# A change to a kernel

A Trainium2 kernel in Tile. Each change is traced through the code before it is run; then its result is given, and at the end why.

## The inputs

From the reference program:

~~~python
D_MODEL = 1024
BATCH = 1
SEQ = 2048
DEPTH = 1
GRID_W = 64
MIX_WIDTH = 2 * D_MODEL
HG_WIDTH = MIX_WIDTH // 2
HG_HEAD_DIM = 128
HG_HEADS = HG_WIDTH // HG_HEAD_DIM
HG_CHUNK = 32
NA_WIDTH = MIX_WIDTH - HG_WIDTH
NA_HEAD_DIM = 64
NA_HEADS = NA_WIDTH // NA_HEAD_DIM
NA_ROWS_MAX = 8
NA_KC = 16
NA_SPAN = 2 * NA_KC
IN_COLS = 5 * HG_WIDTH + 4 * NA_WIDTH
ADA_COLS = 3 * D_MODEL
DEEPNORM_ALPHA = (2 * DEPTH) ** 0.25
DEEPNORM_BETA = (8 * DEPTH) ** -0.25
LN_EPS = 1e-5
RMS_EPS = 1e-6
kernel_name = "hymba_hgrn2_natten_deepnorm_encoder"
_drawn_inputs = setup_inputs
def setup_inputs(seed: int = 0) -> dict:
    key = jax.random.key(seed)
    ks = jax.random.split(key, 12)
    f32 = jnp.float32
    x = jax.random.normal(ks[0], (BATCH, SEQ, D_MODEL), f32)
    c = jax.random.normal(ks[1], (BATCH, D_MODEL), f32)
    ada_w = jax.random.normal(ks[2], (DEPTH, D_MODEL, ADA_COLS), f32) * D_MODEL ** -0.5
    ada_b = jax.random.normal(ks[3], (DEPTH, ADA_COLS), f32) * 0.02
    w_in = jax.random.normal(ks[4], (DEPTH, D_MODEL, IN_COLS), f32) * D_MODEL ** -0.5
    lb_logits = jax.random.normal(ks[5], (2, DEPTH, HG_WIDTH), f32)
    hg_norm_g = 1.0 + 0.02 * jax.random.normal(ks[6], (DEPTH, HG_HEAD_DIM), f32)
    rpb = jax.random.normal(ks[7], (DEPTH, NA_HEADS, 2 * NA_ROWS_MAX - 1, 2 * NA_KC - 1), f32) * 0.1
    w_out = jax.random.normal(ks[8], (DEPTH, MIX_WIDTH, D_MODEL), f32) * (MIX_WIDTH ** -0.5 * DEEPNORM_BETA)
    ln_g = 1.0 + 0.02 * jax.random.normal(ks[9], (DEPTH, D_MODEL), f32)
    ln_b = 0.02 * jax.random.normal(ks[10], (DEPTH, D_MODEL), f32)
    return {"x": x, "c": c, "ada_w": ada_w, "ada_b": ada_b, "w_in": w_in, "lb_logits": lb_logits,
            "hg_norm_g": hg_norm_g, "rpb": rpb, "w_out": w_out, "ln_g": ln_g, "ln_b": ln_b}
def setup_inputs(seed=0):
    import zlib
    import numpy as np
    out = dict(_drawn_inputs(seed))
    spreads = {}
    factors = {'ada_b': 4.584, 'hg_norm_g': 68.912, 'rpb': 62.222, 'ln_g': 22.032, 'ln_b': 23.242}
    for name, (base, spread) in spreads.items():
        noise = np.random.default_rng([zlib.crc32(name.encode()), seed]).standard_normal(out[name].shape)
        drawn = base * np.exp(spread * noise) if base else spread * noise
        out[name] = __import__('jax').numpy.asarray(drawn.astype(out[name].dtype))
    for name, factor in factors.items():
        out[name] = (out[name] * factor).astype(out[name].dtype)
    return out
~~~

## The kernel

This version passes the check below. Parts that the changes do not touch are left out, as marked.

~~~python
import math
from contextlib import ExitStack, contextmanager
from itertools import chain
import concourse.bass as bass
import concourse.tile as tile
from concourse import mybir
from concourse.masks import make_identity
from concourse._compat import with_exitstack
F32 = mybir.dt.float32
F32R = mybir.dt.float32r
U32 = mybir.dt.uint32
AF = mybir.ActivationFunctionType
# ... lines 13 to 16 left out
P = 128
KT = D // P
HALF = 1024
GRP = 512
NHEAD = 8
NPAIR = 8
GW = 64
# ... lines 24 to 27 left out
PRI = 1500
RMS_EPS = 1e-6
KS = (0, 8, 24, 32)
# ... lines 31 to 33 left out
def body(ctx: ExitStack, tc: tile.TileContext, t):
    nc = tc.nc
    dve, act, pool, pe = nc.vector, nc.scalar, nc.gpsimd, nc.tensor
    dma = nc.sync.dma_start
    x, out = t["x"], t["out"]
    cp = ctx.enter_context(tc.tile_pool(name="cp", bufs=1))
# ... lines 40 to 42 left out
    wp = main.enter_context(tc.tile_pool(name="wp", bufs=2))
    sh = main.enter_context(tc.tile_pool(name="sh", bufs=2))
    cur = {}
    @contextmanager
    def psum_phase(name, psb, pmap={}):
        with tc.tile_pool(name="p" + name, bufs=1, space=PSUM, reuse_waits="tile") as q:
            cur.update(psum=q, ps=psb, map=pmap)
            yield
    @contextmanager
    def phase(name, bufs, smap={}):
        with tc.tile_pool(name=name, bufs=1, reuse_waits="tile") as p:
            cur.update(pool=p, bufs=bufs, smap=smap)
            yield
    def dram(name, shape, dt=F32):
        if name in t:
            return t[name]
        return nc.dram_tensor(name, shape, dt, kind="Internal").ap()
    yq = [dram(f"yq{i}", (16, P, 512)) for i in range(4)]
    part_d = dram("part_d", (12, P, 512))
    gate_d = dram("gate_d", (8, P))
    c_d = dram("c_d", (D,))
    hs = [dram(f"hs{k}", (P, 2, HALF)) for k in range(KT)]
    op_d = [dram(f"op{i}", (P, HALF)) for i in range(NHEAD)]
# ... lines 66 to 72 stand in the diff
    tedge = dram("tedge", (NPAIR, 3, 16, 15, 2, 32))
    tint = dram("tint", (NPAIR, 3, 16, 22, 2, 32))
    cnt = [0]
    def nm(s):
        cnt[0] += 1
        return f"{s}_{cnt[0]}"
    def tl(tag, dt=F32, shape=None):
        if tag in cur["smap"]:
            tag = cur["smap"][tag]
            return sh.tile([P, 512], dt, tag=tag, name=nm(tag), bufs=SH[tag])
        return cur["pool"].tile([P, 512] if shape is None else shape, dt, tag=tag, name=nm(tag), bufs=cur["bufs"].get(tag, 1))
    def y_store(i, tok, yv, dma=dma):
        at = yq[i // 4][tok // P:tok // P + 4, :, i % 4 * P:(i % 4 + 1) * P]
        dma(at.rearrange("a p b -> p a b"), yv.rearrange("p (a b) -> p a b", b=P))
    def short(dt=F32):
        return tl("s", dt)
    def ps(tag="mx"):
        if tag == "pj":
            return pp.tile([P, 512], F32, tag=tag, name=nm("pj"))
# ... lines 92 to 108 left out
    def pinned(ins):
        return tc.keep_in_program_order(ins)
# ... lines 111 to 114 left out
        act.activation(r, c8, AF.Exp, scale=-1.0)
# ... lines 116 to 122 left out
            pc = ps("pt")
# ... lines 124 to 129 left out
        for s, (dst, bias) in enumerate(((shift, adab), (scale1, adab1))):
# ... lines 131 to 141 left out
    def gate_sum(m):
        at = adab[:, 16 + m:17 + m]
        for i, dst in enumerate((gsum[:, m:m + 1], gatec[:, m:m + 1])):
            w = mod[m][i]
            pinned(dve.tensor_tensor_reduce(w, w, mod["h"][i], scale=1.0, scalar=at, op0=ALU.mult, op1=ALU.add, accum_out=dst))
            at = dst
# ... lines 148 to 155 left out
        act.activation(dst, l, AF.Exp, scale=-0.5)
# ... lines 157 to 160 left out
    def x_load(g, rows=range(4)):
        xs = []
        for i in rows:
            xt = [tl("x"), tl("x")]
            r0 = g * GRP + i * P
            for a in range(2):
                dma(xt[a], x[r0:r0 + P, a * 512:(a + 1) * 512])
            xs.append(xt)
        return xs
    def x_stat(mv, xs, i, pin=lambda x: x):
        st = cp.tile([P, 2, 6], F32, tag="bnst", name=nm("bnst"), bufs=4)
        for a in range(2):
            pin(dve.bn_stats(st[:, a, :], xs[i][a]))
        dve.bn_aggr(mv[:, i, :], st)
    def x_rates(mv):
        r = cp.tile([P, 4], F32, tag="xr", name=nm("xr"), bufs=2)
        rstd_of(r, mv[:, :, 1])
        b = cp.tile([P, 4], F32, tag="xb", name=nm("xb"), bufs=2)
        dve.scalar_tensor_tensor(b, mv[:, :, 0], -1.0, r, op0=ALU.mult, op1=ALU.mult)
        return mv, r, b
    def x_mv():
        return cp.tile([P, 4, 2], F32, tag="xmv", name=nm("xmv"), bufs=2)
    def x_stats(xs, pin=lambda x: x):
# ... lines 184 to 187 left out
    def x_scale(xs, how, a, on_act=2, rows=range(4), pin=lambda x: x):
        mv, r, b = how
        for i in rows:
            if i < on_act:
                pin(act.activation(xs[i][a], xs[i][a], AF.Identity, scale=r[:, i:i + 1], bias=b[:, i:i + 1]))
            else:
                dve.tensor_scalar(xs[i][a], xs[i][a], mv[:, i, 0:1], r[:, i:i + 1], op0=ALU.subtract, op1=ALU.mult)
    def h_turn(xs, k):
        pt = ps("pt")
# ... lines 197 to 199 left out
    def h_high(pt, k, hi, early=False):
        tmp = short()
        act.activation(tmp, pt, AF.Identity, scale=scale1[:, k:k + 1], bias=shift[:, k:k + 1])
# ... lines 203 to 209 left out
        dve.tensor_tensor(lo, tmp, hi, op=ALU.subtract)
# ... lines 211 to 216 left out
    def load_split(src, nb, alloc=None, pri=PRI, raws=None):
        his, los = [], []
        with tc.high_priority(offset=pri):
            for i in range(nb):
                raw = raws() if raws else wp.tile([P, 512], F32, tag="wraw", name=nm("wr"), bufs=WR)
# ... lines 222 to 237 left out
    def vproj(src, dst, half, feed=None, fine=False):
        his, los = feed.take(4) if feed else load_split(lambda i: src[:, i * 512:(i + 1) * 512], 4)
        for t2 in range(2):
            pzs = [ps("pj"), ps("pj")]
            for k in range(KT):
# ... lines 243 to 249 left out
                if k % 2:
                    if fine and k == KT - 1:
                        yield None
                    if k == KT - 1:
                        for tp, pz in enumerate(pzs):
                            v = tl("vo")
                            with tc.high_priority(offset=PRI):
# ... lines 257 to 259 left out
                                r0 = half * HALF + (t2 * 2 + tp) * 256
# ... lines 261 to 269 left out
        pinned(dve.tensor_tensor(lbt, lg, lg, op=ALU.subtract))
# ... lines 271 to 278 left out
    def hgrn_init():
# ... lines 280 to 286 left out
        for u in range(NHEAD):
            sfb.append(p.tile([P, P], F32, tag=f"sfb{u}", name=f"sfb{u}"))
    def sigmoid(e):
        dve.tensor_scalar_min(e, e, ECAP)
        act.activation(e, e, AF.Ln, bias=1.0)
        act.activation(e, e, AF.Exp, scale=-1.0)
    def rms_out(u, g, o_sb, sg, tok, rest=False):
# ... lines 294 to 306 left out
        act.activation(r, pss, AF.Ln, scale=1.0 / 128.0, bias=eps_rms)
        act.activation(r, r, AF.Exp, scale=-0.5)
        dve.tensor_mul(r, r, o_sb)
        yv = tl("t")
        dve.tensor_tensor(yv, r, sg, op=ALU.mult)
# ... lines 312 to 315 left out
    KUS = 0.68
    def hgrn_dense(u, half, bygroup=False, reload=None, feed=None):
        st = {"e": {}, "q": {}, "v": {}, "sg": {}}
# ... lines 319 to 362 left out
    HTOT = 2 * len(HCOL) * KT * KUS
    def hgrn(u, half, st, tail):
# ... lines 365 to 370 left out
        def rates(d, g):
            col = d * 8 + u
            e = zs[d, g]
            dve.tensor_scalar_min(e, e, ECAP)
            L = tl("g")
            act.activation(L, e, AF.Ln, bias=1.0)
            c = tl("c")
            act.activation(c, e, AF.Ln, scale=lbt[:, col:col + 1], bias=1.0)
            r = tl("g")
            act.activation(r, L, AF.Exp, scale=-1.0, bias=l1m[:, col:col + 1])
            dve.tensor_tensor(e, e, r, op=ALU.mult)
            for b in range(4):
                lo, hi = b * P, (b + 1) * P
                if d == 0:
                    sl = slice(lo, hi)
                else:
                    sl = slice(hi - 1, lo - 1 if lo else None, -1)
                dve.tensor_tensor_scan(c[:, sl], c[:, sl], L[:, sl], 0.0, op0=ALU.add, op1=ALU.subtract)
            return c, e
# ... lines 390 to 415 left out
            pu = ps("pu")
# ... lines 417 to 505 left out
        for g in range(2):
            first = u + half + g == 0
# ... lines 508 to 523 left out
            pu = updates(ke0, v)
            if first:
# ... lines 526 to 528 left out
                pu = held
# ... lines 530 to 533 left out
            pu = updates(ke1, v)
# ... lines 535 to 551 left out
        for _ in tail:
# ... lines 553 to 555 left out
    def hgrn_tail(u, half, sgs, ubs, decs, qibs, os_, decb_all):
        R = None
# ... lines 558 to 563 left out
        for g in (1, 0):
            po = os_[g]
            pend = []
            for b in range(3, -1, -1):
# ... lines 568 to 577 left out
                R = rn
# ... lines 579 to 597 left out
        if half == 1:
# ... lines 599 to 601 left out
            for g in range(2):
                tk = slice(g * 512, (g + 1) * 512)
                qh, ql = tl("cl", F32R), tl("cl", F32R)
                o1, sg = (tl("de" if u == 7 and g else "cl") for _ in range(2))
# ... lines 606 to 615 left out
    def bias_fill():
        bigt = tl("big", shape=[P, 448])
        pool.memset(bigt, BIG)
        rows = tint.rearrange("a j q r h k -> (a j q) (r h k)").rearrange("(x y) m -> y x m", y=P)
        src = bigt.rearrange("p (o m) -> p o m", o=1).to_broadcast([P, 3, 448])
        pinned(dma(rows[:, :, 0:448], src))
        pinned(dma(rows[:, :, 960:1408], src))
    def bias_rows():
        rp = cp.tile([120, 62], F32, name="rp")
        for hh in range(2):
            src = t["rpb"][0, hh * 15, 0:1]
            pinned(dma(rp[:, hh * 31:hh * 31 + 31], bass.AP(src.tensor, src.offset, [[930, 8], [31, 15], [1, 31]])))
        return rp
    def bias_tables(rp):
        nbt = tl("nb", shape=[P, 3072])
        pool.memset(nbt, BIG)
        def put(j, i0, i1, kc0, dk, s0, ds):
# ... lines 633 to 635 left out
            src = bass.AP(rp.tensor, rp[:, s0:s0 + 1].offset, [list(rp.ap[0]), [ds, n], [31, 2], [1, 16]])
# ... lines 637 to 643 left out
    def bias_pair(p):
        src = nb_d[p * 15:(p + 1) * 15].rearrange("r (q m) -> r q m", m=64)
# ... lines 646 to 651 left out
    def load_bias(p, j, kind, pin=lambda x: x):
# ... lines 653 to 666 left out
    pbuf, pb_i = [], [0]
# ... lines 668 to 683 left out
        with tc.high_priority(offset=PRI):
# ... lines 685 to 687 left out
    NCOL = (("q", 5120), ("k", 6144), ("g", 8192))
    NCOL0 = (("k", 6144), ("q", 5120), ("g", 8192))
    def evac(pt):
        raw = tl("raw")
        with tc.high_priority(offset=PRI):
            act.activation(raw, pt, AF.Copy)
        return raw
    class Feed:
        def __init__(self, cts):
            self.cts, self.raws, self.tiles = cts, [], []
        def load(self, n):
            while len(self.raws) < min(n, len(self.cts)):
                wv = t["w_in"][self.cts[len(self.raws)]]
                with tc.high_priority(offset=PRI):
                    self.raws.append([])
                    for i in range(2):
                        raw = wp.tile([P, 512], F32, tag="wraw", name=nm("wr"), bufs=WR)
                        dma(raw, wv[:, i * 512:(i + 1) * 512])
                        self.raws[-1].append(raw)
        def split(self, n):
            self.load(n)
            while len(self.tiles) < min(n, len(self.cts)):
                self.tiles.append(([], []))
                for raw in self.raws[len(self.tiles) - 1]:
                    hi = wp.tile([P, 512], F32R, tag="whi", name=nm("wh"), bufs=4)
                    lo = wp.tile([P, 512], F32R, tag="wlo", name=nm("wl"), bufs=4)
                    tc.keep_in_program_order(act.activation(hi, raw, AF.Copy))
                    dve.tensor_tensor(lo, raw, hi, op=ALU.subtract)
                    for x, y in zip(self.tiles[-1], (hi, lo)):
                        x.append(y)
    class Chunks:
        def __init__(self, srcs):
            self.srcs, self.raws, self.tiles, self.taken, self.due = srcs, [], [], 0, []
        def load(self, n):
            while len(self.raws) < min(n, len(self.srcs)):
                with tc.high_priority(offset=PRI):
                    raw = wp.tile([P, 512], F32, tag="wraw", name=nm("wr"), bufs=WR)
                    dma(raw, self.srcs[len(self.raws)])
                    self.raws.append(raw)
        def split(self, ahead=WR):
            n = len(self.tiles)
            if n == len(self.srcs):
                return
            raw = self.raws[n]
            hi = wp.tile([P, 512], F32R, tag="whi", name=nm("wh"), bufs=4)
            lo = wp.tile([P, 512], F32R, tag="wlo", name=nm("wl"), bufs=4)
            pinned(act.activation(hi, raw, AF.Copy))
            dve.tensor_tensor(lo, raw, hi, op=ALU.subtract)
            self.tiles.append((hi, lo))
            self.load(n + 1 + ahead)
        def free(self, lag=2):
            self.due.append(lag)
        def tick(self):
            self.due = [n - 1 for n in self.due]
            while self.due and self.due[0] <= 0:
                self.due.pop(0)
                self.split()
        def take(self, n):
            self.taken += n
            return Part(self, self.taken - n, 0), Part(self, self.taken - n, 1)
    class Part:
        def __init__(self, feed, at, s):
            self.feed, self.at, self.s = feed, at, s
        def __getitem__(self, i):
            return self.feed.tiles[self.at + i][self.s]
# ... lines 753 to 786 left out
        return (yield from hgrn_dense(0, 0, feed=feed))
    def natten_stream(p, half, feed=None, bygroup=False, early=None):
        raws = {n: [None, None] for n, _ in NCOL}
# ... lines 790 to 812 left out
    VLEN = 8 * 2.9
    def vstream(*pairs):
        for p2 in pairs:
            for _ in vproj(t["w_v"][p2], nv_d[p2], 1):
                yield 2.9
    TILE = ((0, 11), (4, 15), (12, 15), (20, 12))
    KIND = ("top", "mid", "mid", "bot")
    KBASE = (0, 4)
    KPIECE = (((0, 8, 0, 0), (8, 12, 1, 0)), ((0, 8, "k0", 0), (8, 12, "k1", 0), (12, 16, 0, 0), (16, 20, 0, 256), (20, 28, 1, 0)))
    KC, KW = (0, 8, 24, 40), (24, 32, 32, 24)
    def crows(R, j):
        return 5 if j in (0, 3) and TILE[R][1] == 15 else 4
    VROWS = ([[(j, 0, c) for j in range(4)] for c in range(3)],
             [[(1, 1, 0), (2, 1, 0), (0, 1, 0), (3, 1, 0)], [(1, 1, 1), (2, 1, 1), (0, 1, 1), (3, 1, 1)], [(1, 1, 2), (2, 1, 2), (0, 1, 2), (3, 1, 2)],
              [(1, 1, 3), (2, 1, 3), (0, 2, 0), (3, 2, 0)], [(1, 3, 0), (2, 3, 0), (0, 3, 0), (3, 3, 0)], [(1, 3, 1), (2, 3, 1), (0, 3, 1), (3, 3, 1)],
              [(1, 3, 2), (2, 3, 2), (0, 3, 2), (3, 3, 2)], [(0, 2, 1), (3, 2, 1), (0, 2, 2), (3, 2, 2)]])
    keysets = []
    class Prep:
# ... lines 831 to 854 stand in the diff
            keep = pinned if raw is self.bk.get("q") or self.keep else lambda x: x
            keep(act.activation(av[0:64], rv[0:64], AF.Copy))
            keep(act.activation(bv[64:128], rv[64:128], AF.Copy))
            dve.tensor_tensor(av[64:128], rv[0:64], av[0:64], op=ALU.subtract)
            dve.tensor_tensor(bv[0:64], rv[64:128], bv[64:128], op=ALU.subtract)
            self.Q[R] = (a, b)
# ... lines 861 to 866 stand in the diff
            keys = keysets[self.p % len(keysets)]
            keep = pinned if src in self.bk or self.keep else lambda x: x
            for z, x, y in (("KA", top, bot), ("KB", bot, top)):
                z = keys[z]
                keep(act.activation(z[x, o], raw[x], AF.Copy))
                (pinned if self.first and i < 3 else lambda x: x)(nc.gpsimd.dma_start(z[y, o].bitcast(F32), z[x, o].bitcast(F32)))
                dve.tensor_tensor(keys["KL"][x, o], raw[x], z[x, o], op=ALU.subtract)
        def v(self, c, tag=None):
            vt = tl(tag or ("V2" if c > 4 else "V"))
            for i, (j, R, e) in enumerate(VROWS[self.half][c]):
                row, n = (TILE[R][0] + e * crows(R, j), crows(R, j))
                n = min(n, TILE[R][0] + TILE[R][1] - row) if j in (0, 3) else n
                src = nv_d[self.p // 2][row * GW + KC[j], self.p % 2 * P:self.p % 2 * P + 1]
                ins = dma(vt[0:n * KW[j], i * P:(i + 1) * P], bass.AP(src.tensor, src.offset, [[GW * 256, n], [256, KW[j]], [1, P]]))
                if self.p == 7 and c in (5, 6):
                    pinned(ins)
                self.V[row, j, n] = vt[0:n * KW[j], i * P:(i + 1) * P]
        def gate(self, R):
            raw = self.src("g", R)
            sg = tl("sg")
            keep = pinned if raw is self.bk.get("g") or self.keep else lambda x: x
# ... lines 888 to 891 left out
        def piece(self, n, g):
# ... lines 893 to 901 left out
        def table(self, kind, j):
# ... lines 903 to 906 left out
    class Natten:
        def __init__(self, st):
            self.st, self.p, self.half = st, st.p, st.half
            self.r_base = KBASE[self.half]
            self.po, self.left = {}, {}
            self.order = [(R, j) for R in ((1, 2, 3) if self.half else (0,)) for j in range(4)]
        def scores(self, R, j):
            k0, nr = TILE[R]
            bt = self.st.table(KIND[R], j)
            kw = KW[j]
            nk, b0 = nr * kw, KC[j] - KS[j]
            scs = [ps("sc"), ps("sc")]
            qs = [z[:, j * P:(j + 1) * P] for z in self.st.Q[R]]
            keys = keysets[self.p % len(keysets)]
# ... lines 921 to 960 left out
        def turned(self, R, j, ss):
# ... lines 962 to 964 left out
            for hh, s in enumerate(ss):
                ptp = ps("pt")
                for c in range(nch):
                    pe.transpose(ptp[0:cw, c * P:(c + 1) * P], s[:, c * cw:(c + 1) * cw], ident)
                pt = tl("pt")
# ... lines 970 to 976 left out
        def sums(self, R, j, pts):
# ... lines 978 to 980 left out
            k0, nr = TILE[R]
            cr = crows(R, j)
            nch = -(-nr // cr)
            for c in range(nch):
                n = min(cr, nr - c * cr) if j in (0, 3) else cr
                v = self.st.V[k0 + c * cr, j, n]
                for hh in range(2):
                    hs_ = slice(hh * 64, hh * 64 + 64)
# ... lines 989 to 991 left out
            if self.left[R] == 0:
                yv = tl("yv")
                y4 = yv.rearrange("p (r j c) -> p j r c", j=4, c=16)
                o4 = self.po[R].rearrange("p (j r c) -> p j r c", j=4, c=16)[:, :, ::-1, :]
                s4 = self.st.sg[R].rearrange("p (r j c) -> p j r c", j=4, c=16)
                with tc.high_priority(offset=PRI):
                    for j in range(4):
                        dve.tensor_tensor(y4[:, j], o4[:, j], s4[:, j], op=ALU.mult)
                y_store(8 + self.p, R * 512, yv, nc.gpsimd.dma_start if self.half else dma)
    def prep_now(st):
        if st.p == 7:
            return {1: [(st.k, 3), (st.gate, 1)], 2: [(st.k, 4), (st.v, 7)], 4: [(st.table, "bot", 0), (st.gate, 2), (st.v, 5)], 5: [(st.q, 3), (st.v, 6)],
                    6: [(st.table, "bot", 1)], 7: [(st.table, "bot", 3)], 8: [(st.gate, 3)]}
# ... lines 1005 to 1016 stand in the diff
            now, later = prep_now(st), prep_next(nxt) if nxt else {}
        else:
            now, later = {0: [(st.table, "top", 3)]}, first_next(nxt) if nxt else {}
        extra = extra or {}
        for i, (R, j) in enumerate(n.order):
            pipe.append([n, R, j, n.scores(R, j)])
            if st.half and j == 2 and (R < 3 or nxt):
                alone(*((st, R + 1) if R < 3 else (nxt, 1)))
            if i % 2 and len(pipe) > 2:
                for _ in range(2):
                    m, r, c, pts = pipe.pop(0)
                    m.sums(r, c, pts)
            yield 1
            turn(pipe, 2)
            yield 1
            for f, *a in now.get(i, []) + later.get(i, []) + extra.get(i, []):
                f(*a)
        if finish:
            m, r, c, pts = pipe.pop(0)
            m.sums(r, c, pts)
            yield 1
            turn(pipe, 1)
            yield 1
            m, r, c, pts = pipe.pop(0)
            m.sums(r, c, pts)
    def turn(pipe, n):
        if len(pipe) >= n:
            m, r, j, ss = pipe[-n]
            pipe[-n][3] = m.turned(r, j, ss)
    SH = {"e": 8, "q": 4, "vt": 4, "gt": 2, "sg": 4, "bk": 4}
    HPS = ({"tr": 1, "pu": 1, "pa": 1, "pb": 1, "po": 2}, {"ss": "po", "pc": "po"})
# ... lines 1048 to 1059 stand in the diff
        dma(adab, t["ada_b"])
        ws = [([], []) for _ in NCOL0]
        wraw = [[tl("raw"), tl("raw")] for _ in NCOL0]
        feed = Chunks(first_srcs())
        def w_load(a):
            for i in range(3):
                dma(wraw[i][a], t["w_in"][NCOL0[i][1] // P][:, a * 512:(a + 1) * 512])
        def w_split(i, a):
            hi, lo = tl(f"w{i}", F32R), tl("w2l" if i == 2 else f"w{i}", F32R)
            act.activation(hi, wraw[i][a], AF.Copy)
            dve.tensor_tensor(lo, wraw[i][a], hi, op=ALU.subtract)
            ws[i][0].append(hi)
            ws[i][1].append(lo)
        mod_silu()
        xs, mvs, how, pts, tmps = {0: x_load(0)}, {0: x_mv()}, {}, {}, {}
# ... lines 1075 to 1093 left out
        def rates(g):
            how[g] = x_rates(mvs[g])
        def scale(g, a, n, rows=range(4)):
            x_scale(xs[g], how[g], a, n, rows)
# ... lines 1098 to 1115 left out
        xs[1], mvs[1] = x_load(1, (0, 1)), x_mv()
# ... lines 1117 to 1122 left out
        values = vproj(t["w_v"][0], nv_d[0], 0, feed, True)
        rows = {n: [None, None] for n, _ in NCOL0}
# ... lines 1125 to 1153 left out
        for n, (g, k) in enumerate(order):
# ... lines 1155 to 1187 left out
            if (g, k) == (0, 7):
                next(values)
                fourth_mm(pz, k, 0)
                fourth_low()
                ahead()
                for kx in range(KT):
# ... lines 1194 to 1206 stand in the diff
            g, k0 = AB[name]
# ... lines 1208 to 1231 stand in the diff
                for n in ("B11", "B12", "B22", "B21"):
                    ct, h = self.cols[n[2] == "2"], n[1] == "2"
                    raw = tl("wr") if odd else wp.tile([P, 512], F32, tag="wraw", name=nm("wr"), bufs=WR)
                    dma(raw, t["w_in"][ct][:, h * 512:(h + 1) * 512])
                    self.raw[n] = raw
        def combine(self, n):
            r = self.raw
# ... lines 1239 to 1250 stand in the diff
            for m in {0: ("T1", "T2"), 2: ("T3",), 4: ("T4",)}.get(j, ()):
                self.combine(m)
            hi = wp.tile([P, 512], F32R, tag="whi", name=nm("wh"), bufs=4)
            lo = wp.tile([P, 512], F32R, tag="wlo", name=nm("wl"), bufs=4)
            act.activation(hi, self.raw[n], AF.Copy)
            dve.tensor_tensor(lo, self.raw[n], hi, op=ALU.subtract)
            self.w[j] = hi, lo
        def product(self, j):
# ... lines 1259 to 1263 left out
            wh, wl = self.w.pop(j)
            name = self.ORDER[j][0]
            for k in range(4):
                kk = slice(k * P, (k + 1) * P)
                hh, hl = (block_of(name, k, s) for s in range(2))
                for n, (a, b) in enumerate(((wh, hh), (wh, hl), (wl, hh))):
                    pe.matmul(bank, a[:, kk], b, start=(j in (0, 1, 4, 5) and k == 0 and n == 0), stop=(k == 3 and n == 2), skip_group_check=True)
            with tc.high_priority(offset=PRI):
                if j == 0:
                    self.p1 = tl("pu")
                    act.activation(self.p1, bank, AF.Copy)
                elif j in (1, 3):
                    u = tl("pu")
                    dve.tensor_tensor(u, bank, self.p1, op=ALU.add)
                    self.u2, self.u3 = (u, None) if j == 1 else (self.u2, u)
                else:
                    c = tl("c")
                    if j == 2:
# ... lines 1282 to 1302 stand in the diff
        AHD = 2
        for n in range(AHD):
            jobs[n][0].prepare(jobs[n][1])
        for n, (pr, j) in enumerate(jobs):
            if n + AHD < len(jobs):
                jobs[n + AHD][0].prepare(jobs[n + AHD][1])
            pr.product(j)
            if j == 3 and n // 7 + 2 < len(pairs):
                pairs[n // 7 + 2].load(n // 7 % 2)
            if n == len(jobs) - 5:
                second.load(WR)
            if n >= len(jobs) - 2:
                second.split(0)
            if n % 4 == 3 and 1 <= n // 4 + 1 < 8:
                bias_pair(n // 4 + 1)
            if 8 <= n < 40 and n % 4 == 0:
                gate_load(n // 4 - 2)
            if 8 <= n < 40 and n % 4 == 3:
                gate_sum(n // 4 - 2)
    def first_half(preps, feed):
        st = preps[0]
        for n, g in (("k", 0), ("k", 1), ("q", 0), ("g", 0), ("q", 1), ("g", 1)):
            st.piece(n, g)
        preps[1].piece("g", 0)
        for _ in range(WR - 2):
            feed.split(0)
        for j in (0, 1):
            st.table("top", j)
# ... lines 1331 to 1363 stand in the diff
            while done[0] < x and not got:
                try:
                    done[0] += next(dense)
                except StopIteration as e:
                    got.append(e.value)
        total, first = 6 * 2 * KT * KUS + 2 * VLEN + HTOT, 16.0
        feed.load(WR + 4)
        upto(first)
        cum = 0
        for w in range(8):
            extra = {i: slots[4 * w + i] for i in range(4)}
            nxt = preps[w + 1] if w < 7 else None
            for c in natten_woven(st, nxt, pipe, extra, w == 7):
                cum += c
                upto(first + (total - first) * cum / 66)
# ... lines 1379 to 1396 left out
    def weave(mix, dense, total, steps, last=0, ahead=0.0, rest=False):
        got, done, cum = [], [0.0], 0.0
        def upto(x):
            while done[0] < x and not got:
                try:
                    done[0] += next(dense)
                except StopIteration as e:
                    got.append(e.value)
# ... lines 1405 to 1412 left out
            upto(ahead + (total * share - ahead) * cum / steps)
        if last:
            for i, _ in enumerate(tail):
                upto(total * (share + (1 - share) * (i + 1) / last))
        upto(1e5 if rest else 1e9)
        return tail, None if rest else got[0]
# ... lines 1419 to 1429 stand in the diff
    def reload(g):
        for k in range(KT):
            for s in range(2):
                hts[g, k, s] = hp.tile([P, GRP], F32R, tag=f"h{g}_{k}_{s}", name=nm("h"))
                dma(hts[g, k, s].bitcast(F32), hs[k][:, s, g * GRP:(g + 1) * GRP])
    with psum_phase("h", *HPS), phase("h", HB, SMH), tc.manual_schedule(engines={mybir.EngineType.PE}):
        hgrn_init()
        tail = iter(())
        for i in range(16):
            half, u = divmod(i, 8)
            if i < 15:
                nxt = hgrn_dense((i + 1) % 8, (i + 1) // 8, i in (6, 7), reload if i == 6 else None)
                tail, st = weave(hgrn(u, half, st, tail), nxt, HTOT, HSUM + (0 if i else 2))
            else:
                early = []
                raws, dense = natten_stream(0, 1, early=early)
                st0 = Prep(0, 1, raws)
                for n in ("q", "k0", "k1", "g"):
# ... lines 1448 to 1453 left out
    def wo_load(n, *ks):
        for k in ks:
            wraws[k, n] = tl("wr2" if k in (4, 5) else "wr3" if (k, n) in ((6, 0), (7, 0)) else "wr")
            ins = dma(wraws[k, n], t["w_out"][k * P:(k + 1) * P, n * 512:(n + 1) * 512])
# ... lines 1458 to 1465 left out
    def y_raw(tt, q, dma=dma):
        raw = wp.tile([P, 512], F32, tag="wraw", name=nm("yr"), bufs=WR)
# ... lines 1468 to 1470 left out
        raw = y_raw(tt, q)
        hi = wp.tile([P, 512], F32R, tag="whi", name=nm("yh"), bufs=4)
        lo = wp.tile([P, 512], F32R, tag="wlo", name=nm("yl"), bufs=4)
        act.activation(hi, raw, AF.Copy)
        eng.tensor_tensor(lo, raw, hi, op=ALU.subtract)
# ... lines 1476 to 1520 left out
        raw = tl(tag)
# ... lines 1522 to 1527 left out
        hi, lo = w2.get((name, i)) or w2_tiles(name, i, tag)
        act.activation(hi, w2raw[name, i], AF.Copy)
        dve.tensor_tensor(lo, w2raw[name, i], hi, op=ALU.subtract)
# ... lines 1531 to 1537 left out
    class OutPair:
# ... lines 1539 to 1543 left out
        def __init__(self, a, b, cst):
            self.tt, self.part, self.cst = (a, b), a < 12, cst
            self.raw, self.hl, self.xt, self.st, self.mv, self.ran = {}, {}, {}, {}, {}, set()
        def fetch(self, name):
            for m, a, q in self.RAWS.get(name, ()):
                self.raw[m] = wp.tile([P, 512], F32, tag="wraw", name=nm("yr"), bufs=WR)
                dma(self.raw[m], yq[q][self.tt[a]])
        def prepare(self, name):
# ... lines 1552 to 1554 left out
                dve.tensor_tensor(r["S1"][:, SR], r["21"][:, SR], r["22a"][:, SR], op=ALU.add)
# ... lines 1556 to 1560 left out
            src = r[{"S2": "11", "S3": "21", "S4": "12"}.get(name, name)]
# ... lines 1562 to 1626 left out
        def rows(self, a):
            for n in range(2):
                self.xt[a, n] = tl("xt")
                dma(self.xt[a, n], x[self.tt[a] * P:(self.tt[a] + 1) * P, n * 512:(n + 1) * 512])
            self.st[a] = cp.tile([P, 2, 6], F32, tag="bnst", name=nm("bnst"), bufs=4)
        def done(self, a, n, bank, tmp):
            gt, xt = self.cst[0], self.xt[a, n]
# ... lines 1634 to 1648 left out
        def scaled(self, a):
            gt, lng, lnb = self.cst
# ... lines 1651 to 1661 left out
        def store(self, a):
# ... lines 1663 to 1667 left out
    with psum_phase("n1", NPS), phase("n1", NB1, SM1), tc.manual_schedule(engines={mybir.EngineType.PE}):
        natten_init(4, 1)
        st = st0
# ... lines 1671 to 1673 left out
        for _ in range(4):
# ... lines 1675 to 1677 left out
        for _ in range(2):
# ... lines 1679 to 1686 left out
        feed = Feed(cts)
        feed.at = 0
        for u in range(8):
            nxt, extra = None, None
            if u < 7:
                raws, dense = natten_stream(u + 1, 1, feed, u + 1 == 7)
# ... lines 1693 to 1708 left out
        for _ in dense:
# ... lines 1710 to 1775 left out
        pairs = [OutPair(a, a + 1, cst) for a in (12, 0, 2, 4, 6, 8, 10, 14)]
        order = [(pr, m) for pr in pairs for m in pr.TILES]
        at = {(id(pr), m): i for i, (pr, m) in enumerate(order)}
# ... lines 1779 to 1794 left out
        for src, tag in ((gate_row, "lnc"), (t["ln_g"], "lnc"), (t["ln_b"], "lnd")):
# ... lines 1796 to 1865 left out
~~~

## The check

Each version is built for the chip and then run in the instruction-level simulator with its race detector on. The run must end, and the outputs must be finite and agree with the reference within bounds. A version can fail by a data race, a semaphore race, a deadlock, NaN or inf, wrong values, a read of memory that it has not written, or a refusal by the build. The simulator fills memory that was never written with NaN and refuses most reads of bytes that still belong to an earlier tile. Tile gives a tile its slot at its first write; tiles of one tag take their slots in the order in which the code first writes them, while other ready work may be reordered; a deadlock over slots is found when the kernel is built.

## Change 1, to the kernel above

~~~diff
--- before.py
+++ after.py
@@ -66,7 +66,9 @@
     qb_d = [dram(f"qb{i}", (P, 2, HALF)) for i in range(NHEAD)]
     sg_d = [dram(f"sgd{i}", (P, HALF)) for i in range(NHEAD)]
     nq_d = [dram(f"nq{i}", (P, HALF)) for i in range(NPAIR)]
-    nk_d = [dram(f"nk{i}", (P, HALF)) for i in range(NPAIR)]
+    nk_d = [dram("nk0", (P, HALF))]
+    nkh_d = [dram(f"nkh{i}", (2, P, HALF)) for i in range(NPAIR)]
+    nqs_d = [dram(f"nqs{i}", (2, P, 512)) for i in range(NPAIR)]
     nv_d = [dram(f"nv{i}", (SEQ, 256)) for i in range(4)]
     ng_d = [dram(f"ng{i}", (P, 512)) for i in range(NPAIR)]
     nb_d = dram("nb_d", (120, 3072))
@@ -831,24 +833,31 @@
         def __init__(self, p, half, raws):
             self.p, self.half, self.raws = p, half, raws
             self.first = half and p == 0
-            self.keep = p in (0, 7) if half else p > 0
+            self.keep = half and p in (0, 7)
             self.Q, self.V, self.sg, self.bias, self.bk = {}, {}, {}, {}, {}
         def fetch(self, name):
             store, n0, n1 = {"q": (nq_d, 512, 1024), "g": (ng_d, 0, 512), "k0": (nk_d, 256, 768), "k1": (nk_d, 768, 1024)}[name]
             raw = tl("bk")
             dma(raw[:, 0:n1 - n0], store[self.p][:, n0:n1])
             self.bk[name] = raw
-        def fetch_top(self):
-            for n, g, store, n0, n1 in (("k", 0, nk_d, 0, 512), ("q", 0, nq_d, 0, 512), ("k", 1, nk_d, 512, 768)):
-                raw = tl("bk")
-                dma(raw[:, 0:n1 - n0], store[self.p][:, n0:n1])
-                self.raws[n][g] = raw
+        def keys_in(self, o, at, dma=dma):
+            keys, n = keysets[self.p % len(keysets)], o.stop - o.start
+            for z, x in (("KA", slice(0, 64)), ("KB", slice(64, 128))):
+                for y in (slice(0, 64), slice(64, 128)):
+                    dma(keys[z][y, o].bitcast(F32), nkh_d[self.p][0, x, at:at + n])
+            dma(keys["KL"][:, o].bitcast(F32), nkh_d[self.p][1, :, at:at + n])
+        def top_keys(self):
+            self.keys_in(slice(0, 12 * GW), 0)
+        def top_queries(self):
+            self.Q[0] = tuple(tl("Q", F32R) for _ in range(2))
+            for i, z in enumerate(self.Q[0]):
+                dma(z.bitcast(F32), nqs_d[self.p][i])
         def src(self, n, R):
             if self.half == 0:
                 return self.raws[n][0]
             return self.bk[n] if R == 1 else self.raws[n][R - 2]
-        def q(self, R):
-            raw = self.src("q", R)
+        def q(self, R, raw=None):
+            raw = self.src("q", R) if raw is None else raw
             rv = raw.rearrange("p (r j c) -> p j r c", j=4, c=16)[:, :, ::-1, :]
             a, b = tl("Q", F32R), tl("Q", F32R)
             av, bv = (z.rearrange("p (j r c) -> p j r c", j=4, c=16) for z in (a, b))
@@ -861,6 +870,8 @@
         def k(self, i):
             a, b, src, off = KPIECE[self.half][i]
             n = (b - a) * GW
+            if self.half and i < 2 and self.p:
+                return self.keys_in(slice(a * GW, b * GW), (KBASE[1] + a) * GW, nc.gpsimd.dma_start)
             raw = (self.bk[src] if src in self.bk else self.raws["k"][src])[:, off:off + n]
             o = slice(a * GW, b * GW)
             top, bot = slice(0, 64), slice(64, 128)
@@ -1005,12 +1016,11 @@
         return {0: [(st.k, 3), (st.k, 4)], 1: [(st.q, 3), (st.gate, 2)], 2: [(st.v, 7), (st.v, 5), (st.v, 6)], 4: [(st.gate, 3), (st.table, "bot", 0)],
                 6: [(st.table, "bot", 1)], 7: [(st.table, "bot", 3)]}
     def prep_next(st):
-        return {0: [(st.fetch, "q")], 1: [(st.fetch, "k0")], 2: [(st.fetch, "k1")], 3: [(st.fetch, "g")], 4: [(st.q, 1)], 5: [(st.k, 0)],
+        return {0: [(st.fetch, "q")], 3: [(st.fetch, "g")], 4: [(st.q, 1)], 5: [(st.k, 0)],
                 6: [(st.v, 0), (st.v, 1), (st.v, 2)], 7: [(st.q, 2)], 8: [(st.k, 1), (st.k, 2), (st.table, "mid", 0)],
                 10: [(st.v, 3), (st.v, 4), (st.table, "mid", 1)], 11: [(st.table, "mid", 3)] + ([(st.gate, 1)] if st.p < 7 else [])}
     def first_next(st):
-        return {0: [(st.fetch_top,), (st.v, 0)], 1: [(st.table, "top", 0), (st.v, 1), (st.k, 0)], 2: [(st.v, 2), (st.k, 1), (st.q, 0)],
-                3: [(st.table, "top", 1)]}
+        return {0: [(st.top_keys,), (st.v, 0)], 1: [(st.table, "top", 0), (st.top_queries,), (st.v, 1)], 2: [(st.v, 2)], 3: [(st.table, "top", 1)]}
     def natten_woven(st, nxt, pipe, extra=None, finish=False):
         n = Natten(st)
         if st.half:
@@ -1048,12 +1058,12 @@
     NPS = {"sc": 2, "pt": 2, "po": 2}
     HB = {"c": 3, "qi0": 1, "qi1": 2, "v": 2, "pm": 1, "ub": 1, "Sf": 5, "Sb": 5, "pd": 1, "dec": 4, "decb": 1, "dsuf": 1, "g": 3, "ei": 1, "de": 2, "ke": 1, "kx": 1, "qx": 1, "x": 4, "t": 2, "cl": 4, "rh": 1, "rl": 1}
     SB_ = {"ada": 4, "x": 16, "nb": 1}
-    NB0 = {"V": 6, "pbuf": 4, "pt": 4, "yv": 1, "bias": 3, "x": 8, "s": 3}
+    NB0 = {"V": 6, "pbuf": 4, "pt": 4, "yv": 1, "bias": 3, "x": 8, "s": 2}
     NB1 = {"V": 6, "pbuf": 4, "pt": 4, "bias": 3, "Q": 6}
-    SA_ = {"pu": 5, "s": 2}
-    SMA = {"raw": "e", "c": "q", "whole": "sg", "x": "sg", "part": "q", "vo": "vt", "T": "gt", "wr": "bk"}
+    SA_ = {"pu": 5}
+    SMA = {"raw": "e", "c": "q", "whole": "sg", "part": "q", "vo": "vt", "T": "gt", "wr": "bk", "kh": "vt", "Q": "sg"}
     SMS = {"raw": "e", "s": "sg", "w0": "bk", "w1": "q", "w2": "vt", "w2l": "gt", "vo": "vt"}
-    SM0 = {"bk": "bk", "raw": "e", "Q": "q", "sg": "sg", "e": "e", "q": "q", "vo": "vt", "gt": "gt"}
+    SM0 = {"hb": "bk", "raw": "e", "Q": "q", "sg": "sg", "e": "e", "q": "q", "vo": "vt", "gt": "gt"}
     SMH = {"V0": "gt", "e": "e", "q": "q", "vo": "vt", "gt": "gt", "sg": "sg", "raw": "e", "bk": "bk"}
     SM1 = {"raw": "e", "sg": "sg", "vo": "vt", "yv": "vt", "bk": "bk", "V2": "q", "wr": "vt", "wr2": "gt", "wr3": "bk"}
     def startup():
@@ -1194,13 +1204,9 @@
                     fourth_mm(pz, kx, 1)
                 first = evac(pz)
                 next(values)
-            else:
+            elif not g:
                 next(values, None)
-            if g:
-                feed.tick()
-        for _ in values:
-            pass
-        return rows, feed, first
+        return rows, feed, first, values
     AB = {"11": (0, 0), "12": (0, 4), "21": (1, 0), "22": (1, 4)}
     def block_of(name, k, s):
         if name in AB:
@@ -1208,24 +1214,30 @@
             return hts[g, k0 + k, s]
         return sums[name, k, s]
     sums = {}
+    def sum_add(name, k, x, y, op):
+        hi, lo = (tl(f"{name}_{k}_{s}", F32R) for s in range(2))
+        dve.tensor_tensor(lo.bitcast(F32), x, y, op=op)
+        sums[name, k, 0], sums[name, k, 1] = hi, lo
+        return lo.bitcast(F32)
+    def sum_split(name, k):
+        hi, lo = sums[name, k, 0], sums[name, k, 1]
+        act.activation(hi, lo.bitcast(F32), AF.Copy)
+        dve.tensor_tensor(lo, lo.bitcast(F32), hi, op=ALU.subtract)
     def sum_piece(k):
         whole = {}
         for name in ("21", "22", "11", "12"):
             a = tl("whole")
-            pool.tensor_tensor(a, block_of(name, k, 0), block_of(name, k, 1), op=ALU.add)
+            dve.tensor_tensor(a, block_of(name, k, 0), block_of(name, k, 1), op=ALU.add)
             whole[name] = a
-        for name, x, y, op in (("S1", "21", "22", ALU.add), ("S2", "S1", "11", ALU.subtract), ("S3", "11", "21", ALU.subtract), ("S4", "12", "S2", ALU.subtract)):
-            w = tl("part")
-            dve.tensor_tensor(w, whole[x], whole[y], op=op)
-            whole[name] = w
-            hi, lo = (tl(f"{name}_{k}_{s}", F32R) for s in range(2))
-            act.activation(hi, w, AF.Copy)
-            dve.tensor_tensor(lo, w, hi, op=ALU.subtract)
-            sums[name, k, 0], sums[name, k, 1] = hi, lo
+        whole["S1"] = sum_add("S1", k, whole["21"], whole["22"], ALU.add)
+        whole["S2"] = sum_add("S2", k, whole["S1"], whole["11"], ALU.subtract)
+        sum_add("S3", k, whole["11"], whole["21"], ALU.subtract)
+        sum_add("S4", k, whole["12"], whole["S2"], ALU.subtract)
+        sum_split("S2", k)
     class Pair:
         ORDER = (("11", "B11"), ("S2", "T2"), ("12", "B21"), ("S3", "T3"), ("S1", "T1"), ("22", "T4"), ("S4", "B22"))
-        def __init__(self, cols, out):
-            self.cols, self.out = cols, out
+        def __init__(self, cols, st):
+            self.cols, self.st, self.u = cols, st, st.p
             self.raw, self.w = {}, {}
         def load(self, odd):
             with tc.high_priority(offset=PRI):
@@ -1239,12 +1251,12 @@
             if n in ("T1", "T2"):
                 r[n] = tl("T")
                 x, y = {"T1": ("B12", "B11"), "T2": ("B22", "T1")}[n]
-                pool.tensor_tensor(r[n], r[x], r[y], op=ALU.subtract)
+                dve.tensor_tensor(r[n], r[x], r[y], op=ALU.subtract)
             elif n == "T3":
-                pool.tensor_tensor(r["B12"], r["B22"], r["B12"], op=ALU.subtract)
+                dve.tensor_tensor(r["B12"], r["B22"], r["B12"], op=ALU.subtract)
                 r[n] = r["B12"]
             else:
-                pool.tensor_tensor(r["T2"], r["B21"], r["T2"], op=ALU.subtract)
+                dve.tensor_tensor(r["T2"], r["B21"], r["T2"], op=ALU.subtract)
                 r[n] = r["T2"]
         def prepare(self, j):
             n = self.ORDER[j][1]
@@ -1282,21 +1294,38 @@
                         act.activation(c, bank, AF.Copy)
                     else:
                         dve.tensor_tensor(c, bank, self.u2 if j == 6 else self.u3, op=ALU.add)
-                    i, g = {2: (0, 0), 4: (1, 1), 5: (0, 1), 6: (1, 0)}[j]
-                    dma(self.out[i][:, g * GRP:(g + 1) * GRP], c)
-    def dense_half(preps, feed, first, second):
+            if j in (2, 5):
+                hi, lo = tl("kh", F32R), tl("kh", F32R)
+                act.activation(hi, c, AF.Copy)
+                dve.tensor_tensor(lo, c, hi, op=ALU.subtract)
+                g = int(j == 5)
+                for i, z in enumerate((hi, lo)):
+                    dma(nkh_d[self.u][i, :, g * GRP:(g + 1) * GRP], z.bitcast(F32))
+            elif j == 4:
+                dma(nq_d[self.u][:, GRP:2 * GRP], c)
+            elif j == 6:
+                self.st.q(0, c)
+                for i, z in enumerate(self.st.Q.pop(0)):
+                    dma(nqs_d[self.u][i], z.bitcast(F32))
+    def dense_half(preps, feed, first, values, second):
         def ahead():
             preps[1].raws["g"][0] = first
+            for _ in values:
+                feed.tick()
+                yield
             yield from gate_stream(preps[1], feed, (1,))
             for _ in vproj(t["w_v"][1], nv_d[1], 0, feed):
                 feed.tick()
                 yield
         col = dict(NCOL0)
-        pairs = [Pair((col["k"] // P + u, col["q"] // P + u), (nk_d[u], nq_d[u])) for u in range(1, 8)]
+        pairs = [Pair((col["k"] // P + u, col["q"] // P + u), preps[u]) for u in range(1, 8)]
         for i, _ in enumerate(ahead()):
-            if i in (0, 4, 8, 10):
-                sum_piece((0, 4, 8, 10).index(i))
-            if i == 8:
+            if i in (0, 3, 6, 9):
+                sum_piece(i // 3)
+            if i in (12, 14, 16):
+                for k in range(4):
+                    sum_split(("S3", "S1", "S4")[(i - 12) // 2], k)
+            if i == 14:
                 pairs[0].load(0)
         pairs[1].load(1)
         jobs = [(pr, j) for pr in pairs for j in range(7)]
@@ -1331,33 +1360,41 @@
         for c in range(3):
             st.v(c)
         pipe, xs = [], {}
-        def rows(g):
-            xs[g] = x_load(2 + g)
-        how, mvs = {}, {}
-        def stats(g, i):
-            if i == 0:
-                mvs[g] = x_mv()
-            for j in (i, i + 1):
-                x_stat(mvs[g], xs[g], j, pinned)
-            if i:
-                how[g] = x_rates(mvs[g])
-        def scale(g, a):
-            x_scale(xs[g], how[g], a, pin=pinned)
+        mvs, how, sts = {}, {}, {}
+        def rows(g, a, rs):
+            if g not in xs:
+                xs[g], mvs[g] = [[None, None] for _ in range(4)], x_mv()
+            for i in rs:
+                xs[g][i][a] = tl("x")
+                r0 = (2 + g) * GRP + i * P
+                dma(xs[g][i][a], x[r0:r0 + P, a * 512:(a + 1) * 512])
+        def stats(g, a, rs):
+            for i in rs:
+                if a == 0:
+                    sts[g, i] = cp.tile([P, 2, 6], F32, tag="bnst", name=nm("bnst"), bufs=4)
+                pinned(dve.bn_stats(sts[g, i][:, a, :], xs[g][i][a]))
+                if a:
+                    dve.bn_aggr(mvs[g][:, i, :], sts[g, i])
+        def rates(g):
+            how[g] = x_rates(mvs[g])
+        def scale(g, a, rs):
+            x_scale(xs[g], how[g], a, rows=rs, pin=pinned)
         def piece(g, k):
-            a, b = short(F32R), short(F32R)
+            a, b = tl("hb", F32R), tl("hb", F32R)
             h_piece(xs[g], k, a, b)
             dma(hs[k][:, 0, g * GRP:(g + 1) * GRP], a.bitcast(F32))
             dma(hs[k][:, 1, g * GRP:(g + 1) * GRP], b.bitcast(F32))
         slots = {i: [] for i in range(32)}
         slots[1].append((lower_bounds,))
-        for g, i in ((0, 3), (1, 16)):
-            slots[i].append((rows, g))
-            slots[i + 1].append((stats, g, 0))
-            slots[i + 2].append((stats, g, 2))
-            slots[i + 3].append((scale, g, 0))
-            slots[i + 6].append((scale, g, 1))
+        for g, at in ((0, (0, 1, 2, 3, 3, 4, 5, 6, 7, 8, 9, 11, 12, 10)), (1, (14, 15, 18, 18, 16, 17, 20, 21, 22, 22, 23, 25, 26, 24))):
+            for n, (a, rs) in enumerate(((0, (0, 1)), (0, (2, 3)), (1, (0, 1)), (1, (2, 3)))):
+                slots[at[n]].append((rows, g, a, rs))
+                slots[at[4 + n]].append((stats, g, a, rs))
+            slots[at[8]].append((rates, g))
+            for n, (a, rs) in enumerate(((0, (0, 2)), (0, (1, 3)), (1, (0, 2)), (1, (1, 3)))):
+                slots[at[9 + n]].append((scale, g, a, rs))
             for k in range(KT):
-                slots[i + 4 + k].append((piece, g, k))
+                slots[at[13] + k].append((piece, g, k))
         got, done = [], [0.0]
         dense = second_stream(preps, feed)
         def upto(x):
@@ -1419,11 +1456,11 @@
     h_alloc()
     with psum_phase("n0", NPS), tc.manual_schedule(engines={mybir.EngineType.PE}):
         with phase("st", SB_, SMS), tc.manual_schedule(engines={getattr(mybir.EngineType, e) for e in ("PE", "SP", "Activation", "DVE")}):
-            raws, feed, first = startup()
+            raws, feed, first, values = startup()
         with phase("sa", SA_, SMA):
             preps = [Prep(u, 0, raws if u == 0 else {n: [None, None] for n, _ in NCOL}) for u in range(8)]
             second = Chunks(second_srcs())
-            dense_half(preps, feed, first, second)
+            dense_half(preps, feed, first, values, second)
         with phase("n0", NB0, SM0):
             natten_init(4, 0)
             st = first_half(preps, second)
~~~

### Trace

1. The hunks in order.
 - DRAM: `nk_d` shrinks to one entry; `nkh_d` (2,P,1024) and `nqs_d` (2,P,512) are added per pair.
 - `Prep`: `keep` is now `half and p in (0, 7)`; `fetch_top` becomes `keys_in`, `top_keys`, `top_queries`; `q` takes a `raw`; `k` loads by DMA for `half and i < 2 and p`.
 - `prep_next`/`first_next`: `k0`/`k1` fetches go; top loads move to slots 0 and 1.
 - Tags: `s` 3 to 2 in `NB0`, gone from `SA_`; `x` leaves `SMA`; `kh`->`vt`, `Q`->`sg`; `hb`->`bk` replaces `bk` in `SM0`.
 - Startup no longer runs `values` or `feed.tick()` for g=1 and returns `values`.
 - Sums: `sum_add`/`sum_split`; pool adds become DVE ones.
 - `Pair`: outputs, except that of j=4, are split before storing.
 - `dense_half`: drains `values`, new trip numbers.
 - `first_half`: x loads, statistics and scales in half rows, new slot numbers; h pieces in `hb`.

2. DRAM names. Does anything still index `nk_d[u]` with u > 0? In `fetch`, `k0`/`k1` use `store[self.p]`. `prep_next` no longer calls them; the printed fetch of `("q", "k0", "k1", "g")` is for `Prep(0, 1, raws)`, so index 0. `first_half` calls `st.piece("k", ..)` on `preps[0]` only. The body of `piece` is left out; the printed uses close.

3. Key contents. Before: `z[x,o] = Copy(raw[x])`, a copy to `z[y,o]`, and `KL = raw - z`. So KA holds hi of rows 0:64 in both halves, KB hi of rows 64:128 in both halves. `keys_in` reads `nkh_d[..][0, x]` into both y for KA with x=0:64 and KB with x=64:128, and KL from `[1, :]`. `product` writes hi at i=0 and `c - hi` at i=1. The values agree, and since the DMAs move F32 to F32 by `bitcast`, there is no cast on the SP queue.

4. Key offsets. Top: `slice(0, 768)` from 0, the union of pieces (0,8) and (8,12). Half 1, i=0: o=0:512, at=(4+0)*64=256, to 768; the old `k0` was 256:768. i=1: o=512:768, at=(4+8)*64=768, to 1024; the old `k1` was 768:1024. Pieces 2 to 4 still read `self.raws["k"]`. All bounds fit HALF=1024.

5. Product indices. The old map `{2: (0,0), 4: (1,1), 5: (0,1), 6: (1,0)}` had out 0 = nk. New: j=2 gives nkh g=0, j=5 g=1, j=4 `nq_d[..][:, 512:1024]`, j=6 the reordered queries of g=0. Only `fetch("q")` with 512:1024 still reads `nq_d[u]`, and j=4 writes it. Is `c` bound in each of these? The `else` of `elif j in (1, 3)` covers j=2,4,5,6. It is.

6. Queries. `self.st.q(0, c)` makes (a, b), stores `self.Q[0]`, and `pop(0)` returns that pair. `raw is self.bk.get("q")` compares a tile with None, so false; `keep` is false in half 0. `top_queries` loads both from `nqs_d[p]`. Both tiles are fully written: a rows 0:64 by ScalarE and 64:128 by VectorE, b the reverse. Pair 0 never uses `nqs_d`: `top_queries` is called for `nxt`, p>=1.

7. Key WAR. Could `top_keys` at slot 0 overwrite keys that the current pair still reads? It writes `keysets[(p+1) % len]`. The previous version wrote that set at slots 1 and 2, before `scores` of items 2 and 3, and had to give right scores, so the length is at least 2. With 2, the set is pair p-1's, whose four `scores` are emitted before pair p begins. Dependencies on the same tiles order the DMA behind them.

8. Sums. `sum_add` writes the unsplit sum in `lo`, each tile its own tag. S2 reads whole S1 in S1's `lo`; S4 reads whole S2 before `sum_split("S2", k)` replaces it. `sum_split` reads `lo` into hi, then writes lo in place with the same pattern; an exact overlay, element on element. Final writers of hi and lo give F32R outputs. The `whole` tag maps to `sg`, 4 slots, exactly four tiles per piece.

9. Are the S1, S3 and S4 hi tiles written before products read them? That needs `ahead()` to reach trip 16. The old code needed trip 10 from gate plus values alone, so those give at least 11 yields. For g=0, startup calls `next` once for k=0..6 and twice for k=7: 9 calls. That equals one t2 of a fine `vproj` with a yield at every k plus the extra one at k=7. The yield lines are partly left out; on that count t2=1 adds 9, giving at least 20 trips, 0 to 19.

10. Correction to the strength of step 9: the 9 is inferred from the call pattern. The gate and second `vproj` bound is firm; values must add at least 6. If t2=0 used up 9 calls without entering t2=1 (whose group-1 tiles come later), t2=1 has the same loop and so about 9. Trip 16 is reached. The last split (16) precedes the jobs loop in program order.

11. `feed` ticks. Before: 8 ticks in g=1, then a silent drain; now 9 ticks with the same yields. Each is still after its yield, so at most one split comes a tick earlier, after its slot's matmuls have been emitted. `Part.__getitem__` finds tiles no later than before. `pairs[0].load(0)` at 14 instead of 9+8=17 claims four `wraw` slots a little earlier. Splits of the feed chunks do not need the pair's data, and SP is not in a manual order in `sa`, so a waiting load closes no cycle on printed lines.

12. The generator crosses phases: `tl("vo")` maps to `vt` in both, `ps("pj")` comes from `pp`, and `high_priority` does not span a yield.

13. Tags. `kh` takes 2 of 4 `vt` slots, released by two stores; `Q` 2 of 4 `sg` slots after the `whole` tiles are done. `hb` takes 2 of 4 `bk` slots; `s` in `n0` then holds only `tmp`. Who else in `sa` uses `x`? The tag of `gate_load` is left out; no printed line in `sa` takes `x`.

14. x schedule, g=0. Rows at 0,1,2,3; statistics 3,4,5,6, in slot 3 appended before the rows; rates 7; scales 8,9 (a=0), 11,12 (a=1). Pieces at 10+k: k=0..3 at 10..13 use a=0, k=4 at 14 uses a=1. g=1: rows 14,15 reuse the a=0 slots, last read at 13; rows 18,18 reuse a=1, last read at 17. Statistics 16,17,20,21; rates and first scale at 22, rates appended first; 23; 25,26; pieces 24..31, k=4 at 28. The last is slot 31 of 32.

15. `bnst` has 4 slots and `sts[g, 0..3]` are all open between a=0 and a=1: exactly 4. g=0 aggregates at 5 and 6, before g=1 begins at 16. Both halves of each tile are written before `bn_aggr`. `xmv` has 2 slots for two groups.

16. Engines: the pool adds moved to VectorE have SBUF operands that all start at partition 0, so the different-quadrant hang the Trainium skill describes for VectorE does not apply. The new Pool DMAs are plain copies, no PSUM.

17. Weighing. No fault follows from the printed lines. The riskiest new access is the product's read of the late-split S4 hi, closed by trip 16 lying inside at least 20 yields. Behind it stand the earlier `wraw` claim and the removed `x` mapping, whose deciding lines are left out. The forecast is a pass.

Verdict before the run: it passes the check (chance of passing: 77 in 100).

### Result

The version deadlocked.

~~~text
DeadlockException: Deadlock detected!
Tile s_304_1567 (needed by I-1569, InstDMACopy from kernel.py::140) is waiting for a slot of tag 's' of pool 'sa' (bufs=1); all of that tag's slots are held by s_303_1566.
Tile x_331_1678 (needed by I-1680, InstDMACopy from kernel.py::143) is waiting for a slot of tag 'x' of pool 'sa' (bufs=1); all of that tag's slots are held by x_306_1571.
Tile q_664_3295 (needed by I-3297, InstDMACopy from kernel.py::854) is waiting for a slot of tag 'q' of pool 'sh' (bufs=4); all of that tag's slots are held by q_539_2600, q_540_2601, q_594_2935, q_595_2936.
Tile wr_588_2917 (needed by I-2918, InstDMACopy from kernel.py::727) is waiting for a slot of tag 'wraw' of pool 'wp' (bufs=4); all of that tag's slots are held by wr_554_2655, wr_555_2657, wr_562_2712, wr_568_2756.
If the tiles on a line above must be live at the same time, raise bufs= for their tag or give some of them another tag.
  line 1899, in kernel: with tile.TileContext(nc, schedule_with_timeline_sim=True) as tc:
~~~

## Trying a fix

Tags `s` and `x` of pool `sa` have one slot each: the change dropped `"s": 2` from `SA_` and `"x": "sg"` from `SMA`, so `tl` falls back to one buffer. The requests at lines 140 and 143 likely sit in the left-out `gate_load`. `gate_sum` reads `mod["h"][i]` and `mod[m][i]` for i=0 and 1. Likely s_303 and s_304 are the two `mod["h"]` tiles; s_303 stays needed until the last `gate_sum`, so s_304 never gets a slot. The second reduction cannot run, x_306 stays held, and x_331 of the next load waits. The `q` line (854, `top_queries`) and the `wraw` line (727, `Chunks.load`) come later and are likely blocked behind it. A repair needs two `s` slots and at least two for `x`; `sg` has four.

~~~diff
--- before.py
+++ after.py
@@ -1061,6 +1061,6 @@
     NB0 = {"V": 6, "pbuf": 4, "pt": 4, "yv": 1, "bias": 3, "x": 8, "s": 2}
     NB1 = {"V": 6, "pbuf": 4, "pt": 4, "bias": 3, "Q": 6}
-    SA_ = {"pu": 5}
-    SMA = {"raw": "e", "c": "q", "whole": "sg", "part": "q", "vo": "vt", "T": "gt", "wr": "bk", "kh": "vt", "Q": "sg"}
+    SA_ = {"pu": 5, "s": 2}
+    SMA = {"raw": "e", "c": "q", "whole": "sg", "x": "sg", "part": "q", "vo": "vt", "T": "gt", "wr": "bk", "kh": "vt", "Q": "sg"}
     SMS = {"raw": "e", "s": "sg", "w0": "bk", "w1": "q", "w2": "vt", "w2l": "gt", "vo": "vt"}
     SM0 = {"hb": "bk", "raw": "e", "Q": "q", "sg": "sg", "e": "e", "q": "q", "vo": "vt", "gt": "gt"}
~~~

Both `s` tiles can live together, and `x` again draws on four `sg` slots. There it now meets `Q`: one gate pair plus one query pair fill four, and each new pair waits only for uses emitted earlier, since `gate_sum` at n=11, 15 and so on precedes the next load. The printed tags of `sa` need no more space than before the change. The risk is that the `q` or `wraw` wait, or a value fault, stands on its own. Chance of passing: 77 in 100.

The patched version was refused by the build.

~~~text
DOES NOT COMPILE: [INTERNAL_ERROR] [NCC_INLA001] Unhandled exception with message: === BIR verification failed ===
Reason: Instruction output is consumed by FP32r matmult I-1384 but is not rounded to FP32r
Instruction: I-877
Opcode: TensorTensor
Instruction Source: (TensorTensor: I-877)Source Kernel "kernel:"File "kernel.py",line 1219
Output index: 0
Argument AP:
Access Pattern: [[512,128],[1,512]]
Offset: 0
Memory Location: {S2_0_1_177_876}@SB<0,153824>(128x2048)#Internal DebugInfo: <S2_0_1_177_876||[128, 512]>
[cut]
~~~

### A second try, on top of the first

The deadlock over slots is gone, and a second fault that it hid shows. The message, cut after its `Memory Location` line, names I-877 at line 1219, the `tensor_tensor` of `sum_add`, whose output S2_0_1 an FP32r matmul (I-1384) consumes without rounding. That line writes the plain sum into `lo.bitcast(F32)`; later `sum_split` overwrites `lo` with F32R values, and `product` reads it through `block_of`. The refused write is the earlier F32 one, so the later rounding write did not satisfy the build. S1, S3 and S4 take the same line. The sum needs an F32 tile no matmul reads; `part`, still mapped to `q`, gives four slots. Twelve sums cannot then all be held unsplit until trips 12 to 16, so here each piece is split before the next begins.

~~~diff
--- before.py
+++ after.py
@@ -1216,12 +1216,14 @@
     sums = {}
     def sum_add(name, k, x, y, op):
+        w = tl("part")
+        dve.tensor_tensor(w, x, y, op=op)
+        sums[name, k] = w
+        return w
+    def sum_split(name, k):
+        w = sums.pop((name, k))
         hi, lo = (tl(f"{name}_{k}_{s}", F32R) for s in range(2))
-        dve.tensor_tensor(lo.bitcast(F32), x, y, op=op)
+        act.activation(hi, w, AF.Copy)
+        dve.tensor_tensor(lo, w, hi, op=ALU.subtract)
         sums[name, k, 0], sums[name, k, 1] = hi, lo
-        return lo.bitcast(F32)
-    def sum_split(name, k):
-        hi, lo = sums[name, k, 0], sums[name, k, 1]
-        act.activation(hi, lo.bitcast(F32), AF.Copy)
-        dve.tensor_tensor(lo, lo.bitcast(F32), hi, op=ALU.subtract)
     def sum_piece(k):
         whole = {}
@@ -1323,7 +1325,7 @@
             if i in (0, 3, 6, 9):
                 sum_piece(i // 3)
-            if i in (12, 14, 16):
-                for k in range(4):
-                    sum_split(("S3", "S1", "S4")[(i - 12) // 2], k)
+            if i in (2, 5, 8, 11):
+                for name in ("S3", "S1", "S4"):
+                    sum_split(name, i // 3)
             if i == 14:
                 pairs[0].load(0)
~~~

Every sum tile a matmul reads is now written only as F32R. A piece fills four `q` slots with S1 to S4; the splits at trips 2, 5, 8 and 11 free them before the next piece at 3, 6 and 9, and before any `c`. The tags and `sa` totals stay as they were. The first try also shows the build got past slots; the simulator has not yet run, so races or wrong values elsewhere in the change remain the risk. Chance of passing: 77 in 100.

The patched version passed the check.

The pass clears the build's refusal, and with it the fault for the check. It gives up the in-place sums and the splits at trips 12, 14 and 16. The patched version was not run on a chip. "at least two for `x`" is not shown: one `x` slot with two for `s` was never tried. What the first try placed in `gate_load` was a guess at left-out lines.

## Why change 1 failed

Tiles that are live together need as many slots as there are tiles. The rule comes from `tl`, whose `cur["bufs"].get(tag, 1)` gives an unlisted tag one slot, and from the first message. Before the change, `"s": 2` gave both `s` tiles of the message a slot; that they are the pair which `gate_sum` reads in all eight calls is inferred, since the lines that take them are left out. Before the change, `x` shared the four slots of `sg`.

The second fault has its own rule, from the build's refusal: a `tensor_tensor` that writes a tile read by an FP32r matmul must itself write rounded FP32r, even if a later instruction rounds the same bytes. Before the change, `part` kept the plain sum out of the matmul's tiles.

On a chip. The build stops while the instructions are being ordered, so no program exists and nothing reaches a chip.

The trace in hindsight. Step 13 went wrong. It looked at `s` only in `n0` and never asked who takes `s` in `sa`, although step 1 had noted that the tag was "gone from `SA_`". For `x` it asked, then let the question drop with "no printed line in `sa` takes `x`".

The printed code gave the test. `dense_half` calls `gate_load` and `gate_sum` in `sa`, and the diff leaves both calls alone. The tables of the kernel before the change held exactly `"s": 2` and an `x` mapping.

Step 8 fell short. "Final writers of hi and lo give F32R outputs" is true, but the build also objects to the earlier F32 write through `lo.bitcast(F32)`. Every writer of those tiles had to be asked about, not only the last.

Step 17 placed the `x` mapping behind the S4 read and omitted `s`; the `s` entry deserved first rank. Its sentence "No fault follows from the printed lines" was also too strong, since the refused write through `lo.bitcast(F32)` stands in a printed line of the diff. The counts of trips in steps 9 and 10 are contradicted by no message; the patched version no longer splits as late as trip 16.

To carry over. When a change deletes a tag from a phase's buffer or mapping table, find the tag's users that remain in that phase, calls to unchanged helpers included. Then compare the default slot count with the number of tiles those helpers keep live together. When a change reuses an operand of an FP32r matmul as scratch, check the type of each compute write to it, not only of the last.
